# A change to a kernel

A Trainium2 kernel in raw Bass. Each change is traced through the code before it is run; then its result is given, and at the end why.

## The inputs

From the reference program:

~~~python
D_MODEL = 1024
BATCH = 1
SEQ = 128
DEPTH = 2
DEC_BATCH = 1
DEC_SEQ = 256
PAST_LEN = 128
GRID_W = 64
N_EVEN = (DEPTH + 1) // 2
N_ODD = DEPTH // 2
N_MOD = 6
EPS = 1e-6
SSD_HEADDIM = 64
SSD_HEADS = D_MODEL // SSD_HEADDIM
D_SSD = SSD_HEADS * SSD_HEADDIM
SSD_GROUPS = 4
SSD_STATE = 128
SSD_CHUNK = 128
CONV_W = 5
CONV_CH = D_SSD + 2 * SSD_GROUPS * SSD_STATE
D_SGU = D_MODEL
SGU_GROUPS = 4
SGU_GDIM = D_SGU // SGU_GROUPS
SGU_CHUNK = 128
IN_COLS = D_SSD + CONV_CH + 2 * SSD_HEADS + 2 * D_SGU
MLA_HEADS = 8
Q_RANK = 384
KV_RANK = 256
QK_NOPE = 128
QK_ROPE = 64
V_HEAD = 128
QK_DIM = QK_NOPE + QK_ROPE
ROPE_AXIS = QK_ROPE // 2
ROPE_THETA = 10000.0
Q_BLOCK = 128
D_FF = 2816
N_EXPERTS = 8
TOP_K = 2
MOE_BLOCK = 128
kernel_name = 'hybrid_ssd_sgu_mla_dit_step'
~~~

The reference program's inputs, by name, type and shape:

~~~text
x_prompt: float32 [1, 128, 1024]
x_sample: float32 [1, 256, 1024]
c: float32 [1, 1024]
state_ssm: float32 [1, 1, 2, 16, 64, 128]
cache_ckv: float32 [1, 1, 128, 256]
cache_kpe: float32 [1, 1, 128, 64]
c_ctx: float32 [1024]
w_mod: float32 [2, 1024, 6144]
b_mod: float32 [2, 6144]
w_in: float32 [1, 1024, 5152]
conv_w: float32 [1, 5, 2048]
conv_b: float32 [1, 2048]
dt_bias: float32 [1, 2, 16]
a_log: float32 [1, 2, 16]
d_skip: float32 [1, 16]
ssd_norm: float32 [1, 1024]
sgu_norm: float32 [1, 1024]
w_sp: float32 [1, 4, 128, 128]
b_sp: float32 [1, 4, 128]
w_out: float32 [1, 2048, 1024]
ffn_w_gate: float32 [1, 1024, 2816]
ffn_w_up: float32 [1, 1024, 2816]
ffn_w_down: float32 [1, 2816, 1024]
w_dq: float32 [1, 1024, 384]
q_a_norm: float32 [1, 384]
w_uq: float32 [1, 384, 1536]
w_dkv: float32 [1, 1024, 320]
kv_a_norm: float32 [1, 256]
w_ukv: float32 [1, 256, 2048]
q_norm: float32 [1, 192]
k_norm: float32 [1, 192]
w_o: float32 [1, 1024, 1024]
router: float32 [1, 1024, 8]
moe_w_gate: float32 [1, 8, 1024, 2816]
moe_w_up: float32 [1, 8, 1024, 2816]
moe_w_down: float32 [1, 8, 2816, 1024]
~~~

## The kernel

This version passes the check below. Parts that the changes do not touch are left out, as marked.

~~~python
# ... lines 1 to 3 stand in the diff
from concourse import mybir
F32 = mybir.dt.float32
I32 = mybir.dt.int32
U32 = mybir.dt.uint32
ACT = mybir.ActivationFunctionType
ALU = mybir.AluOpType
AXX = mybir.AxisListType.X
P = 128
D = 1024
KT = D // P
NT = 3
TOK = NT * P
LAT = 2 * P
EPS = 1e-6
NMOD = 6 * KT
HEADS, HD, GROUPS, STATE = 16, 64, 4, 128
HPG = HEADS // GROUPS
CCT = 16
CW = 5
PAD = CW // 2
RAW = PAD + P + PAD + LAT + PAD
CVW = RAW - 2 * PAD
TOK0 = [0, P + PAD, 2 * P + PAD]
SGRP, SGD = 4, 256
MH, QR, KVR, NOPE, ROPE, VH = 8, 384, 256, 128, 64, 128
QK = NOPE + ROPE
KTILES = 4
FF = 2816
FT = FF // P
# ... lines 33 to 35 left out
RING = 4
# ... lines 37 to 40 left out
NPIECE, PGROUPS = 3, 4
NGROUP = NPIECE * PGROUPS
QD = D // 4
HTOK = 192
PAIRS = 11
NW = len(WIDTHS) - 1
MRING = 14
MSLOT = 2048
NJ = [256, 256, 192]
ROWS = 2 * TOK
MOST = [12, 4, 12, 6, 12, 5, 8, 4]
NP = [-(-m // PGROUPS) for m in MOST]
UNITS = [-(-m // 2) for m in MOST]
# ... lines 54 to 59 stand in the diff
GU = [(2 * j, 2) for j in range(10)] + [(20, 1), (21, 1)]
GU_LAST = [f0 + n - 1 for f0, n in GU]
DN = [(dp, fh) for dp in range(4) for fh in range(2)]
FH = FT // 2
# ... lines 64 to 85 left out
def hybrid_trunk(nc, x_prompt, x_sample, c, state_ssm, cache_ckv, cache_kpe, c_ctx, w_mod, b_mod,
# ... lines 87 to 91 left out
    with ctx:
        def sb(name, shape, dt=F32):
            return ctx.enter_context(nc.sbuf_tensor(name, shape, dt))
        def sem(name):
            return ctx.enter_context(nc.semaphore(name))
        ring = sb("ring", [P, RING, SLOT])
        X = sb("X", [P, NT, D])
        HTXN = sb("HTXN", [P, 2 * KT * TOK])
        HT = HTXN[:, 0:KT * TOK].rearrange("p (k t) -> p k t", k=KT)
        XN = HTXN[:, KT * TOK:].rearrange("p (t d) -> p t d", t=NT)
        consts_np = constants()
        CST = sb("CST", [P, consts_np.shape[1]])
        ident, upper, lower, ones = (CST[:, n * P:(n + 1) * P] for n in range(4))
        beyond, before = CST[:, 4 * P:5 * P], CST[:, 5 * P:6 * P]
# ... lines 106 to 115 left out
        modT = sb("modT", [P, 2, NMOD, 2])
        GB = sb("GB", [P, 2, D])
        wrt = sb("wrt", [P, KT, NE])
        stat = sb("stat", [P, 160])
        sv = sb("sv", [P, 2, KT])
        gcol = sb("gcol", [P, 4])
        MOE_ARENA = 14592
        ARENA_SLOTS = 6
        ARENA = MOE_ARENA + ARENA_SLOTS * MSLOT
        arena = sb("arena", [P, ARENA])
# ... lines 126 to 146 left out
        cv_a, raw_a, z_a, u_a, v_a, bt_a, w_a, sgn_r = lay([CCT * CVW, 4 * RAW, NT * D, NT * D, NT * D, NT * 512, 2048, D])
# ... lines 148 to 164 left out
        YT = cv_a[:, 0:2 * KT * TOK].rearrange("p (k t) -> p k t", k=2 * KT)
        aT_a, sg_a, tmp_a, ws_a, first_a, mid_a, gu_a = lay([FT * TOK, 2 * TOK, 1024, 3 * 2048, TOK, 3 * HTOK, 4 * TOK])
        aT = aT_a.rearrange("p (f t) -> p f t", f=FT)
        wsum = ws_a.rearrange("p (b s k n) -> p b s k n", b=3, s=4, k=4)
        first_p = first_a.rearrange("p (b t) -> p b t", b=2)
        mid, ends = mid_a[:, 0:HTOK], mid_a[:, HTOK:]
# ... lines 171 to 176 stand in the diff
        kTn = kt_a.rearrange("p (h t) -> p h t", h=MH)
# ... lines 178 to 189 left out
        junk = xn_a[:, 1152:1152 + MH * QK]
# ... lines 191 to 201 left out
        xe = HTXN[:, 0:KT * TOK].rearrange("p (g k t) -> p g k t", g=NGROUP, k=KT)
# ... lines 203 to 257 left out
        ring_full = [sem(f"ring_full{s}") for s in range(RING)]
        mslot_full = [sem(f"mslot_full{s}") for s in range(MRING)]
        bank_full = [sem(f"bank_full{b}") for b in range(BANKS)]
        bank_free = [sem(f"bank_free{b}") for b in range(BANKS)]
# ... lines 262 to 266 left out
        dve_step, = sems("dve_step")
        sq_done, ms_ready, rt_ready = sems("sq_done", "ms_ready", "rt_ready")
        xn_ready, x_updated, mod_ready, sv_ready = sems("xn_ready", "x_updated", "mod_ready", "sv_ready")
# ... lines 270 to 274 left out
        y_begun, r_ready, rf_ready, cd_ready, wm_ready, y_ready, yn_ready = sems("y_begun", "r_ready", "rf_ready", "cd_ready", "wm_ready", "y_ready", "yn_ready")
# ... lines 276 to 281 stand in the diff
        ex8_arg, ex8_ready, sel_ready, route_ready = sems("ex8_arg", "ex8_ready", "sel_ready", "route_ready")
        ps_ready, moe_used, h2_turned = sems("ps_ready", "moe_used", "h2_turned")
        junk_read = sem("junk_read")
# ... lines 285 to 294 left out
        MOD_READY = {(0, 2): 2, (0, 5): 3, (1, 2): 4, (1, 5): 5}
# ... lines 296 to 298 left out
        chunks, where, released = [], {}, {}
# ... lines 300 to 352 left out
        def part(label, k, n, at=0):
            return ring[:, where[label][0], at:at + k * n].rearrange("p (k n) -> p k n", k=k)
        def pair_chunks(j):
            return [("ffn", "gu", i) for i, (f0, _) in enumerate(GU) if f0 // 2 == j]
        def quarter_w(n, f, k):
            label = pair_chunks(n // 2)[-f]
            wide = GU[label[2]][1]
# ... lines 360 to 365 stand in the diff
        def filled(label):
            b, n = place[label]
            return bank_full[b], n
        def drained(label):
            b, n = place[label]
            return bank_free[b], n
# ... lines 372 to 443 left out
        TURNS = [(t, g) for t in range(NT) for g in range(GROUPS)]
# ... lines 445 to 450 stand in the diff
        const_dram = nc.inline_tensor(consts_np, name="tables").ap()
        x_rows = nc.dram_tensor("expert_rows", [ROWS + TOK, D], F32, kind="Internal").ap()
        y_rows = nc.dram_tensor("expert_out", [2 * ROWS + TOK, D], F32, kind="Internal").ap()
        x_lines, y_lines = (a.rearrange("r (q n) -> (r q) n", q=4) for a in (x_rows, y_rows))
        def plain(e):
# ... lines 456 to 460 left out
        def _(pe):
            mm, tp = nc.tensor.matmul, nc.tensor.transpose
            def fill(label, bank=None):
                if bank is None and turn[0] % BANKS == held_bank[0]:
                    turn[0] += 1
                b = turn[0] % BANKS if bank is None else bank
                turn[0] += bank is None
                fills[b] += 1
                place[label] = (b, fills[b])
                if fills[b] > 1:
                    pe.wait_ge(bank_free[b], fills[b] - 1)
                return PSUM[b], bank_full[b]
            def landed(label):
                pe.wait_ge(ring_full[where[label][0]], where[label][1])
            held_bank = [None]
            used = [0]
            def used_amid(label, last):
                used[0] += 1
                last.then_inc(chunk_used, 1)
                released[label] = (chunk_used, used[0])
# ... lines 481 to 483 left out
            def blocks(label, sources, ready=None, n=0):
                bank, full = fill(label)
                if ready is not None:
                    keep_awake(bank, n)
                    pe.wait_ge(*ready)
# ... lines 489 to 494 stand in the diff
            keep_awake(bank, 4)
            pe.wait_ge(prow_loaded, 16 * 8)
            tp(bank[:, 0:112], praw[0:112, 0, :], ident[0:112, 0:112])
            tp(bank[:, 112:223], praw[0:111, 1, :], ident[0:111, 0:111]).then_inc(full, 1)
# ... lines 499 to 525 left out
            def mod_grouped(name, layer, j):
                label, group = ("mod", layer, j), MOD_GROUP[name]
                n = group.index((layer, j))
                landed(label)
                w = part(label, KT, 512)
                if n == 0:
                    pe.wait_ge(svz_ready, 1)
                    bank, full = fill(("mr", name))
                    held_bank[0] = place["mr", name][0]
                bank = PSUM[held_bank[0]]
                for k in range(KT):
                    q = 32 * (k % 4)
                    last = mm(bank[q:q + 32, :], svz[:, k, 30 - 2 * n:62 - 2 * n], w[:, k, :],
                              start=(n == 0 and k < 4), stop=(n == len(group) - 1 and k >= 4))
                if n < len(group) - 1:
                    used_amid(label, last)
                else:
                    last.then_inc(bank_full[held_bank[0]], 1)
                    released[label] = filled(("mr", name))
# ... lines 545 to 552 left out
            def gate_rows(layer, which, n, sides=(0, 1)):
                pe.wait_ge(mod_ready, MOD_READY[layer, which])
                for s in sides:
                    for half in range(2):
                        bank, full = fill(("gb", n, s, half))
                        for k in range(4):
                            m = which * KT + 4 * half + k
                            last = tp(bank[:, k * P:(k + 1) * P], modT[:, layer, m, s:s + 1].to_broadcast([P, P]), ident)
                        last.then_inc(full, 1)
            def token_major(name, label, lhs, kt, width):
                landed(label)
                w = part(label, kt, width)
                for t in range(NT):
                    bank, full = fill((name, t))
                    for k in range(kt):
                        last = mm(bank[:, 0:width], lhs[:, k, t * P:(t + 1) * P], w[:, k, :], start=(k == 0), stop=(k == kt - 1))
                    last.then_inc(full, 1)
                released[label] = filled((name, NT - 1))
# ... lines 571 to 732 left out
            mod_group_columns("scan")
# ... lines 734 to 773 stand in the diff
            ht_ready(1)
            def half_product(bank, at, a, b, first, last_):
                for k in range(4):
                    ins = mm(bank[:, at:at + HTOK], a[:, k, :], b[:, k, :], start=(first and k == 0), stop=(last_ and k == 3))
                return ins
            def plain_products(n):
                bank, full = first_plain if n == 0 else fill(("plain", n))
                half_product(bank, 0, quarter_w(n, 0, 0), quarter_x(0, 0), True, False)
                half_product(bank, HTOK, quarter_w(n, 0, 1), quarter_x(1, 0), False, True).then_inc(full, 1)
# ... lines 783 to 795 left out
            for j in range(PAIRS):
# ... lines 797 to 807 left out
                for label in pair_chunks(j):
                    released[label] = filled(("both", 2 * j + 1))
                if j < 5:
# ... lines 811 to 837 stand in the diff
                blocks(("ckvT", t), [ckv[:, t, k * P:(k + 1) * P] for k in range(2)])
            turn_ckv(3)
            mod_grouped("mla", 1, 7)
# ... lines 841 to 1123 left out
        def _(act):
            act_fn = nc.scalar.activation
            squares = [0]
            def copy(out, in_):
                return act_fn(out, in_, ACT.Copy)
            def square_sum(label, col, src, junk_):
                if label[0] != "n":
                    act.wait_ge(sq_done, squares[0])
                squares[0] += 1
                sq_at[label] = squares[0]
                act_fn(junk_, src, ACT.Square, accum_out=root_at(label)[1][:, col:col + 1]).then_inc(sq_done, 1)
            def root(label, n):
                i, cols = root_at(label)
                act.wait_ge(ms_ready, i)
                act_fn(cols[:, 0:n], cols[:, 0:n], ACT.Sqrt).then_inc(rt_ready, 1)
            def evacuate(label, pairs):
                act.wait_ge(*filled(label))
                for out, src in pairs:
                    last = copy(out, src)
                last.then_inc(drained(label)[0], 1)
            def bank_of(label):
                return PSUM[place[label][0]]
# ... lines 1146 to 1150 left out
            def mod_group(name, before_it):
                act.wait_ge(*filled(before_it))
                evacuate(("mr", name), [(mrow[:, 0, :], bank_of(("mr", name))[:, :])])
            def norm_squares(n):
                for t in range(NT):
# ... lines 1156 to 1161 stand in the diff
                    label = ("nt", n, t, half)
# ... lines 1163 to 1167 left out
            def gates(n, sides=(0, 1)):
                for s in sides:
                    for half in range(2):
                        evacuate(("gb", n, s, half), [(GB[:, s, 512 * half:512 * half + 512], bank_of(("gb", n, s, half))[:, :])])
# ... lines 1172 to 1181 left out
            act_fn(sv[:, :, :].rearrange("p s k -> p (s k)"), colT[:, 0, 0:16], ACT.Silu).then_inc(sv_ready, 1)
# ... lines 1183 to 1188 stand in the diff
            root(("n", 0), NT)
# ... lines 1190 to 1194 left out
            act.wait_ge(mod_ready, 1)
# ... lines 1196 to 1199 left out
            for col, norm in enumerate((k_norm, q_norm)):
                act.dma_start(gcol[:, col:col + 1], norm[0, 0:NOPE].rearrange("(p o) -> p o", o=1)).then_inc(small_loaded, 16)
# ... lines 1202 to 1277 left out
            act.wait_ge(*filled(("own", 1, 1)))
# ... lines 1279 to 1281 left out
            for i in range(len(TURNS)):
# ... lines 1283 to 1285 left out
                act_fn(EW[:, i % 2, :], bank_of(("sc", i))[:, :], ACT.Exp).then_inc(drained(("sc", i))[0], 1)
                if i + 1 < len(TURNS):
# ... lines 1288 to 1293 stand in the diff
                for half in range(2):
                    label = ("yu", t, half)
                    evacuate(label, [(YT[:, 8 + 4 * half:12 + 4 * half, t * P:(t + 1) * P], bank_of(label)[:, :].rearrange("p (k t) -> p k t", k=4))])
            for t in range(NT):
# ... lines 1298 to 1311 stand in the diff
                for n in (2 * j, 2 * j + 1):
                    act.wait_ge(*filled(("plain", n)))
                    if n >= 2:
                        act.wait_ge(*drained(("mid", n - 2)))
                    copy(first_p[:, n % 2, :], bank_of(("plain", n))[:, 0:HTOK]).then_inc(first_ready, 1)
                act.wait_ge(*drained(("ends", 2 * j)))
                if j > 0:
                    act.wait_ge(hidden_ready, j)
# ... lines 1320 to 1328 stand in the diff
            def ckv_turned(t):
                evacuate(("ckvT", t), [(ckvT[:, :, t * P:(t + 1) * P], bank_of(("ckvT", t))[:, 0:2 * P].rearrange("p (k t) -> p k t", k=2))])
# ... lines 1331 to 1406 left out
            for n, (h, t) in enumerate(HEAD_TILES):
# ... lines 1408 to 1411 left out
                act_fn(PR[:, n % 4, 0:kn], bank_of(("s", n))[:, 0:kn], ACT.Exp, bias=nmx[:, n:n + 1], scale=QK ** -0.5,
# ... lines 1413 to 1418 stand in the diff
            norm_squares(3)
# ... lines 1420 to 1423 left out
            for t in range(NT):
                evacuate(("h2", t, 0), [(H2[:, t, 0:512], bank_of(("h2", t, 0))[:, :])])
            for t in range(NT):
                act.wait_ge(*drained(("h2", t, 0)))
# ... lines 1428 to 1435 stand in the diff
            def gated(j, u, e):
# ... lines 1437 to 1456 left out
        def _(dve):
            v = nc.vector
            steps = [0]
            def then(ins):
                steps[0] += 1
                ins.then_inc(dve_step, 1)
                dve.wait_ge(dve_step, steps[0])
            def note(ins):
                steps[0] += 1
                ins.then_inc(dve_step, 1)
                return steps[0]
            def bank_of(label):
                return PSUM[place[label][0]]
            def inverse_root(label, n, width):
                i, cols = root_at(label)
                cols = cols[:, 0:n]
                v.tensor_scalar(cols, cols, 1.0 / width, EPS, ALU.mult, ALU.add).then_inc(ms_ready, 1)
                dve.wait_ge(rt_ready, i)
                then(v.reciprocal(cols, cols))
# ... lines 1476 to 1481 stand in the diff
            def modulated(n, layer, i, tiles=range(NT), half=1):
# ... lines 1483 to 1490 left out
            def add_bias(layer, j):
                label = ("mc", layer, j)
                dve.wait_ge(*filled(label))
                v.tensor_tensor(modT[:, layer, 4 * j:4 * j + 4, :], bank_of(label)[:, 0:8].rearrange("p (m s) -> p m s", s=2),
                                bmodc[:, layer, 4 * j:4 * j + 4].unsqueeze(2).broadcast_to([P, 4, 2]), ALU.add).then_inc(drained(label)[0], 1)
            def add_group_bias(name, scales, ready):
                label, n = ("mc", name), 0
                dve.wait_ge(*filled(label))
                for layer in range(2):
                    js = [j for l, j in MOD_GROUP[name] if l == layer]
                    for m in range(4 if js else 0):
                        at = modT[:, layer, 4 * js[0] + m:4 * (js[-1] + 1):4, :]
# ... lines 1503 to 1507 left out
                for layer, i in scales:
                    sc = modT[:, layer, i * KT:(i + 1) * KT, :]
                    last = v.tensor_scalar(sc, sc, 1.0, None, ALU.add)
                if not scales:
# ... lines 1512 to 1523 stand in the diff
                                dve.wait_ge(*drained(("gb", n, ss, half)))
                    dve.wait_ge(*filled(label))
                    turn_ = NT * j + t
                    if turn_ >= 2:
                        dve.wait_ge(*added[turn_ - 2])
                    o = ftmp[:, turn_ % 2, 0:width]
                    v.tensor_tensor(o, bank_of(label)[:, 0:width], GB[:, s, n0:n0 + width], ALU.mult).then_inc(drained(label)[0], 1)
                    dve.wait_ge(*drained(label))
                    x = X[:, t, n0:n0 + width]
                    last = v.tensor_tensor(x, x, o, ALU.add)
                    if final:
                        last.then_inc(x_updated, 1)
                        added[turn_] = (x_updated, NT * n + t + 1)
                    else:
                        added[turn_] = (dve_step, note(last))
# ... lines 1539 to 1653 left out
                    v.tensor_tensor(s2, s2, bank_of(("own", d, half))[:, :], ALU.add).then_inc(drained(("own", d, half))[0], 1)
# ... lines 1655 to 1680 left out
            for i, (t, g) in enumerate(TURNS):
# ... lines 1682 to 1692 left out
                if g % 2 == 0 and i > 0:
# ... lines 1694 to 1699 stand in the diff
                v.tensor_scalar(Y[:, t, :], Y[:, t, :], r[:, 0:1], None, ALU.mult).then_inc(yn_ready, 1)
            for t in range(NT):
                label = ("yy", t, 1)
                dve.wait_ge(*filled(label))
# ... lines 1704 to 1711 stand in the diff
            def weight_sums(n):
                if n % 2 == 0:
                    for label in pair_chunks(n // 2):
                        dve.wait_ge(ring_full[where[label][0]], where[label][1])
                if n >= 3:
                    dve.wait_ge(*filled(("both", n - 3)))
                w11, w12, w21, w22 = (quarter_w(n, a, b) for a in range(2) for b in range(2))
                s1, s2, s3, s4 = (wsum[:, n % 3, i] for i in range(4))
                step = note(v.tensor_tensor(s1, w21, w22, ALU.add))
                v.tensor_tensor(s3, w11, w21, ALU.subtract)
                dve.wait_ge(dve_step, step)
                step = note(v.tensor_tensor(s2, s1, w11, ALU.subtract))
                dve.wait_ge(dve_step, step)
                v.tensor_tensor(s4, w12, s2, ALU.subtract).then_inc(wsum_ready, 1)
            def combine(n):
                kind, p1 = n % 2, first_p[:, n % 2, :]
                out = gate_up[:, kind, :]
                dve.wait_ge(first_ready, n + 1)
                v.tensor_tensor(out[:, 0:HTOK], p1, bank_of(("plain", n))[:, HTOK:TOK], ALU.add).then_inc(drained(("plain", n))[0], 1)
                dve.wait_ge(*filled(("mid", n)))
                v.tensor_tensor(mid, p1, bank_of(("mid", n))[:, 0:HTOK], ALU.add).then_inc(drained(("mid", n))[0], 1)
                dve.wait_ge(*drained(("mid", n)))
                dve.wait_ge(*filled(("both", n)))
                both = bank_of(("both", n))
                then(v.tensor_tensor(ends.rearrange("p (b t) -> p b t", b=2), both[:, 0:TOK].rearrange("p (b t) -> p b t", b=2),
                                     mid.unsqueeze(1).broadcast_to([P, 2, HTOK]), ALU.add))
                v.tensor_tensor(out[:, 3 * HTOK:], ends[:, HTOK:], both[:, 0:HTOK], ALU.add).then_inc(drained(("both", n))[0], 1)
                v.tensor_tensor(out[:, HTOK:3 * HTOK], ends, bank_of(("ends", n))[:, 0:TOK], ALU.add).then_inc(drained(("ends", n))[0], 1)
# ... lines 1740 to 1743 left out
            x11, x12, x21, x22 = (quarter_x(a, b) for a in range(2) for b in range(2))
            step = note(v.tensor_tensor(xsum[:, 0], x12, x11, ALU.subtract))
            v.tensor_tensor(xsum[:, 2], x22, x12, ALU.subtract)
            dve.wait_ge(dve_step, step)
            step = note(v.tensor_tensor(xsum[:, 1], x22, xsum[:, 0], ALU.subtract))
            dve.wait_ge(dve_step, step)
            v.tensor_tensor(xsum[:, 3], x21, xsum[:, 1], ALU.subtract).then_inc(xsum_ready, 1)
            weight_sums(1)
            for n in range(FT):
# ... lines 1753 to 1758 stand in the diff
                    dve.wait_ge(silu_ready, j + 1)
# ... lines 1760 to 1767 stand in the diff
            def head_norm(i):
                kind, t = TILES[i]
                b = i % 2
                i_root, cols = root_at(("kq", i))
                dve.wait_ge(sq_done, sq_at[("kq", i)])
                v.tensor_reduce(cols, junk_h, AXX, ALU.add).then_inc(junk_read, 1)
# ... lines 1774 to 1784 left out
                turn = [turns[kind == "q"][t - 1][:, n].unsqueeze(1).broadcast_to([P, MH, 2, 16]) for n in range(4)]
# ... lines 1786 to 1887 left out
            def own(a):
                return a.unsqueeze(2).broadcast_to([P, NE, NE])
# ... lines 1890 to 1918 left out
            then(v.tensor_tensor(dest[:, 1, :], dest[:, 1, :], dest[:, 0, :], ALU.subtract))
            v.tensor_copy(dest_i, small[:, 256:262]).then_inc(dest_ready, 1)
# ... lines 1921 to 1929 stand in the diff
            dve.wait_ge(ex8_ready, 1)
# ... lines 1931 to 2104 left out
        def _(sp):
# ... lines 2106 to 2138 left out
            first_mla = [l for l, _ in chunks].index(("mod", 1, 5))
# ... lines 2140 to 2145 stand in the diff
                load(n)
# ... lines 2147 to 2152 left out
            def moe_load(n):
# ... lines 2154 to 2156 left out
                if kind == "d":
                    src = moe_w_down[0, bass.ds(e, 1), 1024 * j:1024 * j + NJ[j] // 32 * P, :]
                    src = src.rearrange("a (p c) n -> p (a c) n", p=P)[:, 2 * hk:2 * hk + 2, :]
                    sp.dma_start(slot[:, 0:2 * D].rearrange("p (k n) -> p k n", k=2), src).then_inc(full, 16)
# ... lines 2161 to 2240 left out
def kernel(**inputs):
# ... lines 2242 to 2247 left out
    for name in _INS:
        a = _np.ascontiguousarray(inputs[name])
        arrays[f"in_{name}_dram"] = a
        args.append(nc.dram_tensor(f"in_{name}_dram", a.shape, _mybir.dt.from_np(a.dtype), kind="ExternalInput").ap())
    for i, (shape, dtype) in enumerate(_OUTS):
        dt = _mybir.dt.from_np(_np.dtype(dtype))
        args.append(nc.dram_tensor(f"out_{i}_dram", shape, dt, kind="ExternalOutput").ap())
# ... lines 2255 to 2257 left out
~~~

## The check

Each version is built for the chip and then run in the instruction-level simulator with its race detector on. The run must end, and the outputs must be finite and agree with the reference within bounds. A version can fail by a data race, a semaphore race, a deadlock, NaN or inf, wrong values, a read of memory that it has not written, or a refusal by the build. The simulator fills memory that was never written with NaN and refuses most reads of bytes that still belong to an earlier tile. The race detector takes semaphore waits and drains, with what follows from them, as order. Queue order serves between TensorE's matmuls and transposes, except in the row-tile case below; on another engine it does not order a compute instruction's write after an earlier compute instruction's read, whatever the distance. It also counts as data races, when nothing orders them, two engines on one PSUM bank and 32-partition quadrant, reads included; two matmuls from different row tiles of one tiling mode into one bank and quadrant; and two Pool instructions in which different Q7 cores both read or both write the same 16 partitions, the cores being counted from each operand's start partition. A wait on an engine's compute instruction covers its earlier compute instructions. Most reads of SBUF or PSUM bytes last written under another tensor's name are refused, padding included.

## Change 1, to the kernel above

~~~diff
--- before.py
+++ after.py
@@ -1,3 +1,4 @@
+from collections import namedtuple
 from contextlib import ExitStack
 import numpy as np
 import concourse.bass as bass
@@ -54,6 +55,7 @@
 NOROW = 16384.0
 NLATE = NGROUP - PGROUPS
 SPARSE = [0, 2, 4, 6]
+Halves = namedtuple("Halves", "name half w x w_sums x_sums first out mid ends gated junk")
 LIKELY = [192, 64, 160, 64, 128, 96, 96, 96]
 PAGE = 256
 HEAD_SLOT = {64: 0, 96: 16, 128: 48, 160: 80, 192: 112, 256: 164, 384: 48}
@@ -171,6 +173,31 @@
         gate_up = gu_a.rearrange("p (s n) -> p s n", s=2)
         xsum = HTXN[:, KT * TOK:].rearrange("p (s k t) -> p s k t", s=4, k=4)
         ftmp = tmp_a.rearrange("p (b n) -> p b n", b=2)
+        DSUM = FH * P
+        free_a, free_b, worn = arena[:, 18880:21560], arena[:, 24920:ARENA], arena[:, FT * TOK + 2 * TOK:FT * TOK + 2 * TOK + 7168]
+        down_sum_at = [[[(0, FH, free_a[:, 0:DSUM])], [(0, FH, free_b[:, 0:DSUM])],
+                        [(0, 9, free_a[:, DSUM:DSUM + 9 * P]), (9, FH, free_b[:, DSUM:DSUM + (FH - 9) * P])]],
+                       [[(0, FH, worn[:, DSUM * i:DSUM * i + DSUM])] for i in range(3)]]
+        hidden_sum = [a.rearrange("p (f t) -> p f t", f=FH) for a in
+                      (worn[:, 3 * DSUM:3 * DSUM + FH * HTOK], HTXN[:, 0:FH * HTOK], HTXN[:, FH * HTOK:2 * FH * HTOK])]
+        def in_tiles(pieces):
+            return [(f0, f1, a.rearrange("p (f n) -> p f n", f=f1 - f0)) for f0, f1, a in pieces]
+        def half_stages(part):
+            down = Halves("d", FH, lambda n, d, k: part(("ffn", "dn", n, k), FH, 2 * P)[:, :, P * d:P * d + P],
+                          lambda k, t: aT[:, FH * k:FH * k + FH, HTOK * t:HTOK * t + HTOK],
+                          lambda n, i: in_tiles(down_sum_at[n % 2][i]), hidden_sum, first_p, gate_up, mid, ends,
+                          sg_a.rearrange("p (a t) -> p a t", a=2), arena[:, 15552:16320])
+            OSUM, OX = KT * P, KT * HTOK
+            scratch, behind = u_a, arena[:, CCT * CVW + 4 * RAW + 2 * NT * D:CCT * CVW + 4 * RAW + 2 * NT * D + 3 * OX]
+            weights = [HTXN[:, 0:3 * OSUM], z_a]
+            spread = Halves("o", KT, lambda n, d, k: part(("wout", n), 2 * KT, 2 * P)[:, KT * k:KT * k + KT, P * d:P * d + P],
+                            lambda k, t: YT[:, KT * k:KT * k + KT, HTOK * t:HTOK * t + HTOK],
+                            lambda n, i: in_tiles([(0, KT, weights[n % 2][:, OSUM * i:OSUM * i + OSUM])]),
+                            [behind[:, OX * i:OX * i + OX].rearrange("p (f t) -> p f t", f=KT) for i in range(3)],
+                            scratch[:, 0:TOK].rearrange("p (b t) -> p b t", b=2), scratch[:, TOK:5 * TOK].rearrange("p (s n) -> p s n", s=2),
+                            scratch[:, 5 * TOK:5 * TOK + HTOK], scratch[:, 5 * TOK + HTOK:6 * TOK + HTOK],
+                            sgn_r[:, 0:2 * TOK].rearrange("p (a t) -> p a t", a=2), XN[:, 0, :])
+            return spread, down
         (v4_a, kt_a, kp_a, qt_a, qp_a, kq_a, ckvT_a, ckv_a, kpe_a, qaT_a) = lay(
             [KTILES * D, MH * 512, 4 * 512, MH * TOK, 4 * TOK, 2 * MH * QK, 2 * 512, KTILES * KVR, KTILES * ROPE, 3 * TOK])
         VV = v4_a.rearrange("p (k n) -> p k n", k=KTILES)
@@ -276,6 +303,8 @@
         qa_ready, ckv_ready, kq_ready, kpe_ready = sems("qa_ready", "ckv_ready", "kq_ready", "kpe_ready")
         wsum_ready, xsum_ready, first_ready, silu_ready, hidden_ready = sems(
             "wsum_ready", "xsum_ready", "first_ready", "silu_ready", "hidden_ready")
+        w_summed, x_summed, first_copied = ({s: sem(f"{what}_{s}") for s in "od"} for what in ("w_summed", "x_summed", "first_copied"))
+        act_gated, dve_gated = ({s: sem(f"{what}_{s}") for s in "od"} for what in ("act_gated", "dve_gated"))
         act_ready, xe_ready, y_gated_ready, tokens_full, gate_ready = sems(
             "act_ready", "xe_ready", "y_gated_ready", "tokens_full", "gate_ready")
         mx_ready, pr_ready = sems("mx_ready", "pr_ready")
@@ -360,6 +389,7 @@
             w = part(label, KT, wide * P, 2048 * (n % 2))
             at = P * f if wide == 2 else 0
             return w[:, 4 * k:4 * k + 4, at:at + P]
+        spread, down = half_stages(part)
         def quarter_x(k, t):
             return HT[:, 4 * k:4 * k + 4, HTOK * t:HTOK * t + HTOK]
         fills, place, turn = [0] * BANKS, {}, [0]
@@ -445,6 +475,7 @@
         w_release, sq_at, added = {}, {}, {}
         ROOTS = ([("n", 0), "v", ("y", 0), ("y", 1), ("y", 2), ("n", 1), ("n", 2), ("kq", 0), "ckv", "qa"]
                  + [("kq", i) for i in range(1, 7)] + [("n", 3)])
+        PARTED_NORMS = (1, 2)
         def root_at(label):
             n = ROOTS.index(label)
             return n + 1, stat[:, 8 * n:8 * n + 8]
@@ -489,6 +520,37 @@
                 for k, src in enumerate(sources):
                     last = tp(bank[:, k * P:(k + 1) * P], src, ident)
                 last.then_inc(full, 1)
+            def run(st, bank, at, w, x, first, last_):
+                for f in range(st.half):
+                    ins = mm(bank[:, at:at + HTOK], w(f), x[:, f, :], start=(first and f == 0), stop=(last_ and f == st.half - 1))
+                return ins
+            def own(st, n, d, k):
+                w = st.w(n, d, k)
+                return lambda f: w[:, f, :]
+            def weight_sum(st, n, i):
+                at = {f: a[:, f - f0, :] for f0, f1, a in st.w_sums(n, i) for f in range(f0, f1)}
+                return lambda f: at[f]
+            def summed_halves(st, n):
+                pe.wait_ge(w_summed[st.name], n + 1)
+                def ends_():
+                    bank, full = fill((st.name + "ends", n))
+                    run(st, bank, 0, weight_sum(st, n, 2), st.x(1, 1), True, False)
+                    pe.wait_ge(x_summed[st.name], 1)
+                    run(st, bank, HTOK, own(st, n, 1, 1), st.x_sums[2], False, True).then_inc(full, 1)
+                if n < 3:
+                    ends_()
+                bank, full = fill((st.name + "mid", n))
+                run(st, bank, 0, weight_sum(st, n, 1), st.x_sums[1], True, True).then_inc(full, 1)
+                bank, full = fill((st.name + "both", n))
+                run(st, bank, 0, weight_sum(st, n, 0), st.x_sums[0], True, False)
+                run(st, bank, HTOK, own(st, n, 1, 0), st.x(0, 1), False, True).then_inc(full, 1)
+                if n == 3:
+                    ends_()
+            def turned_halves(st, n):
+                pe.wait_ge(dve_gated[st.name], n + 1)
+                for half in range(2):
+                    blocks((st.name + "T", n, half), [st.gated[:, d, t * P:(t + 1) * P] for t in ((0, 1) if half == 0 else (2,)) for d in range(2)],
+                           (act_gated[st.name], n + 1) if half == 0 else None)
             pe.wait_ge(const_loaded, 16)
             pe.wait_ge(banks_zero, 1)
             bank, full = fill("col")
@@ -734,40 +796,41 @@
             for t in range(NT):
                 for half in range(2):
                     blocks(("yu", t, half), [U[:, t, (4 * half + k) * P:(4 * half + k + 1) * P] for k in range(4)])
-            gate_rows(0, 2, 0)
-            landed(("wout", 0))
-            w = part(("wout", 0), 16, 256)
-            early_out = []
-            for t in range(2):
-                for half in range(2):
-                    pe.wait_ge(*drained(("yu", t, half)))
-                bank, full = fill((("wout", 0, "p"), t))
-                early_out.append((bank, full))
-                for k in range(KT, 2 * KT):
-                    mm(bank[:, 0:256], YT[:, k, t * P:(t + 1) * P], w[:, k, :], start=(k == KT), stop=False)
+            begun = []
+            for n in range(2):
+                landed(("wout", n))
+                for t in range(2):
+                    for half in range(2):
+                        pe.wait_ge(*drained(("yu", t, half)))
+                begun.append(fill(("oplain", n)))
+                run(spread, begun[n][0], HTOK, own(spread, n, 0, 1), spread.x(1, 0), True, False)
             for t in range(NT):
                 pe.wait_ge(yn_ready, t + 1)
                 for half in range(2):
                     blocks(("yy", t, half), [Y[:, t, (4 * half + k) * P:(4 * half + k + 1) * P] for k in range(4)])
-            for t in range(2):
+            for t in range(NT):
                 for half in range(2):
                     pe.wait_ge(*drained(("yy", t, half)))
-                bank, full = early_out[t]
-                for k in range(KT):
-                    last = mm(bank[:, 0:256], YT[:, k, t * P:(t + 1) * P], w[:, k, :], start=False, stop=(k == KT - 1))
+                    pe.wait_ge(*drained(("yu", t, half)))
+            for n, (bank, full) in enumerate(begun):
+                run(spread, bank, 0, own(spread, n, 0, 0), spread.x(0, 0), False, True).then_inc(full, 1)
+            summed_halves(spread, 0)
+            released[("wout", 0)] = filled(("oboth", 0))
+            summed_halves(spread, 1)
+            released[("wout", 1)] = filled(("oboth", 1))
+            turned_halves(spread, 0)
+            for n in (2, 3):
+                bank, full = fill(("oplain", n))
+                landed(("wout", n))
+                for k in range(2):
+                    last = run(spread, bank, HTOK * k, own(spread, n, 0, k), spread.x(k, 0), k == 0, k == 1)
                 last.then_inc(full, 1)
-            for half in range(2):
-                pe.wait_ge(*drained(("yu", 2, half)))
-                pe.wait_ge(*drained(("yy", 2, half)))
-            bank, full = fill((("wout", 0, "p"), 2))
-            for k in range(2 * KT):
-                last = mm(bank[:, 0:256], YT[:, k, 2 * P:3 * P], w[:, k, :], start=(k == 0), stop=(k == 2 * KT - 1))
-            last.then_inc(full, 1)
-            released[("wout", 0)] = filled((("wout", 0, "p"), 2))
-            for j in range(1, 4):
-                token_major(("wout", j, "p"), ("wout", j), YT, 16, 256)
-            for j in (10, 11):
-                mod_grouped("ffn", 0, j)
+                turned_halves(spread, n - 1)
+                summed_halves(spread, n)
+                released[("wout", n)] = filled(("oboth" if n == 2 else "oends", n))
+            mod_grouped("ffn", 0, 10)
+            turned_halves(spread, 3)
+            mod_grouped("ffn", 0, 11)
             to_feature_major(1)
             first_plain = fill(("plain", 0))
             keep_awake(first_plain[0], 5)
@@ -811,27 +874,35 @@
                     mod_grouped("ffn", 1, j)
                 if j == 7:
                     mod_group_columns("ffn")
-                if j == 9:
-                    gate_rows(0, 5, 1)
-            pe.wait_ge(hidden_ready, PAIRS)
-            for dp in range(4):
-                banks = [fill(("down", dp, t)) for t in range(NT)]
-                for fh in range(2):
-                    label = ("ffn", "dn", dp, fh)
-                    landed(label)
-                    w = part(label, FH, 256)
-                    for t in range(NT):
-                        for f in range(FH):
-                            last = mm(banks[t][0][:, 0:256], aT[:, FH * fh + f, t * P:(t + 1) * P], w[:, f, :],
-                                      start=(fh == 0 and f == 0), stop=(fh == 1 and f == FH - 1))
-                        if fh == 1:
-                            last.then_inc(banks[t][1], 1)
-                    if fh == 0:
-                        used_amid(label, last)
-                    else:
-                        released[label] = filled(("down", dp, NT - 1))
-            for j in (5, 6):
-                mod_grouped("mla", 1, j)
+            for n in range(2):
+                bank, full = fill(("dplain", n))
+                landed(("ffn", "dn", n, 0))
+                if n == 0:
+                    pe.wait_ge(hidden_ready, FH // 2 + 1)
+                run(down, bank, 0, own(down, n, 0, 0), down.x(0, 0), True, False)
+                landed(("ffn", "dn", n, 1))
+                if n == 0:
+                    pe.wait_ge(hidden_ready, PAIRS)
+                run(down, bank, HTOK, own(down, n, 0, 1), down.x(1, 0), False, True).then_inc(full, 1)
+            summed_halves(down, 0)
+            summed_halves(down, 1)
+            for k in range(2):
+                released[("ffn", "dn", 0, k)] = filled(("dboth", 0))
+                released[("ffn", "dn", 1, k)] = filled(("dboth", 1))
+            turned_halves(down, 0)
+            for n in (2, 3):
+                bank, full = fill(("dplain", n))
+                for k in range(2):
+                    landed(("ffn", "dn", n, k))
+                    last = run(down, bank, HTOK * k, own(down, n, 0, k), down.x(k, 0), k == 0, k == 1)
+                last.then_inc(full, 1)
+                turned_halves(down, n - 1)
+                summed_halves(down, n)
+                for k in range(2):
+                    released[("ffn", "dn", n, k)] = filled(("dboth" if n == 2 else "dends", n))
+            mod_grouped("mla", 1, 5)
+            turned_halves(down, 3)
+            mod_grouped("mla", 1, 6)
             to_feature_major(2)
             pe.wait_ge(cache_loaded, 32)
             def turn_ckv(t):
@@ -1156,6 +1227,31 @@
                     if n > 0:
                         act.wait_ge(x_updated, NT * (n - 1) + t + 1)
                     square_sum(("n", n), t, X[:, t, :], XN[:, t, :])
+            def root_ahead():
+                act_fn(stat[:, 152:153], ident[:, 0:1], ACT.Sqrt)
+            def gated_halves(st, which, norm):
+                for n in range(4):
+                    act.wait_ge(*filled((st.name + "plain", n)))
+                    if n >= 2:
+                        act.wait_ge(*drained((st.name + "mid", n - 2)))
+                    copy(st.first[:, n % 2, :], bank_of((st.name + "plain", n))[:, 0:HTOK]).then_inc(first_copied[st.name], 1)
+                    if n == 3:
+                        for half in range(2):
+                            act.wait_ge(*drained((st.name + "T", 2, half)))
+                        for t in range(NT):
+                            square_sum(("n", norm), NT + t, X[:, t, 0:768], st.junk[:, 0:768])
+                    if n > 0:
+                        act.wait_ge(*filled((st.name + "T", n - 1, 1)))
+                    out = st.out[:, n % 2, :].rearrange("p (a t) -> p a t", a=2)
+                    m = which * KT + 2 * n
+                    act.wait_ge(*drained((st.name + "plain", n)))
+                    act_fn(st.gated[:, 0, 0:P], out[:, 0, 0:P], ACT.Copy, scale=modT[:, 0, m, 0:1])
+                    act.wait_ge(*drained((st.name + "ends", n)))
+                    act_fn(st.gated[:, 0, P:], out[:, 0, P:], ACT.Copy, scale=modT[:, 0, m, 1:2])
+                    act_fn(st.gated[:, 1, 0:P], out[:, 1, 0:P], ACT.Copy, scale=modT[:, 0, m + 1, 0:1]).then_inc(act_gated[st.name], 1)
+                for t in range(NT):
+                    act.wait_ge(x_updated, NT * (norm - 1) + t + 1)
+                    square_sum(("n", norm), t, X[:, t, 768:], st.junk[:, 0:256])
             def modulated(n, layer, i, tiles=range(NT), half=0):
                 for t in tiles:
                     s = 0 if t == 0 else 1
@@ -1183,6 +1279,7 @@
             act.wait_ge(sv_ready, 1)
             act.wait_ge(svz_zero, 1)
             copy(svz[:, :, 30:32], sv[:, :, :].rearrange("p s k -> p k s")).then_inc(svz_ready, 1)
+            root_ahead()
             mod_row(0, 0)
             act.wait_ge(x_loaded, 32)
             norm_squares(0)
@@ -1288,6 +1385,7 @@
                     cb_dt(i + 1)
                 if i + 2 < len(TURNS):
                     dt_a_forward(i + 2)
+            root_ahead()
             mod_group("scan", ("sc", len(TURNS) - 1))
             act.wait_ge(state_out, 32)
             for t in range(NT):
@@ -1298,14 +1396,14 @@
                 act.wait_ge(y_ready, t + 1)
                 square_sum(("y", t), 0, Y[:, t, :], Z[:, t, :])
                 root(("y", t), 1)
-            gates(0)
             for t in range(NT):
                 label = ("yy", t, 0)
                 act.wait_ge(*filled(label))
                 for k in range(4):
                     last = act_fn(YT[:, k, t * P:(t + 1) * P], bank_of(label)[:, k * P:(k + 1) * P], ACT.Copy, scale=ssdn[:, k:k + 1])
                 last.then_inc(drained(label)[0], 1)
-            norm_squares(1)
+            act.wait_ge(mod_ready, MOD_READY[0, 2])
+            gated_halves(spread, 2, 1)
             root(("n", 1), NT)
             modulated(1, 0, 3)
             for j in range(PAIRS):
@@ -1320,9 +1418,9 @@
                 act_fn(sg_a, gate_up[:, 0, :], ACT.Silu).then_inc(silu_ready, 1)
                 if j == 5:
                     mod_group("ffn", ("mc", "scan"))
-                if j == 9:
-                    gates(1)
-            norm_squares(2)
+            root_ahead()
+            act.wait_ge(mod_ready, MOD_READY[0, 5])
+            gated_halves(down, 5, 2)
             root(("n", 2), NT)
             act.wait_ge(mod_ready, 3)
             modulated(2, 1, 0)
@@ -1413,6 +1511,7 @@
                        accum_out=psum_[:, n:n + 1]).then_inc(drained(("s", n))[0], 1)
                 if n >= 2:
                     probs_turned(n - 2)
+            root_ahead()
             probs_turned(len(HEAD_TILES) - 2)
             probs_turned(len(HEAD_TILES) - 1)
             gates(2)
@@ -1428,8 +1527,9 @@
                 act.wait_ge(*drained(("h2", t, 1)))
                 copy(h2_rows[:, t, :].rearrange("p (q c r) -> p q c r", q=4, c=KT),
                      H2[:, t, :].rearrange("p (c q r) -> p q c r", q=4, c=KT)).then_inc(h2_turned, 1)
-            evacuate(("ga0", 0), [(xe[:, 0:PGROUPS, 0:4, :].rearrange("p g k t -> p k g t"),
-                                   bank_of(("ga0", 0))[:, :].rearrange("p (k g t) -> p k g t", k=4, g=PGROUPS))])
+            for q in range(2):
+                evacuate(("ga0", q), [(xe[:, 0:PGROUPS, 4 * q:4 * q + 4, :].rearrange("p g k t -> p k g t"),
+                                       bank_of(("ga0", q))[:, :].rearrange("p (k g t) -> p k g t", k=4, g=PGROUPS))])
             gates(3)
             act.wait_ge(ex8_arg, 1)
             act_fn(gpair[:, 0:3], gpair[:, 0:3], ACT.Exp).then_inc(ex8_ready, 1)
@@ -1476,6 +1576,9 @@
                 return root_at(label)[1]
             def normalise(n):
                 dve.wait_ge(sq_done, sq_at[("n", n)])
+                if n in PARTED_NORMS:
+                    cols = root_at(("n", n))[1]
+                    then(v.tensor_tensor(cols[:, 0:NT], cols[:, 0:NT], cols[:, NT:2 * NT], ALU.add))
                 r = inverse_root(("n", n), NT, D)
                 for t in range(NT):
                     v.tensor_scalar(XN[:, t, :], X[:, t, :], r[:, t:t + 1], None, ALU.mult).then_inc(xn_ready, 1)
@@ -1512,12 +1615,67 @@
                     last = dve.nop()
                 last.then_inc(mod_ready, 1)
                 dve.wait_ge(mod_ready, ready)
+            def halves_of_weights(st, n):
+                if n >= 2:
+                    dve.wait_ge(*filled((st.name + "both", n - 2)))
+                w11, w12, w21, w22 = (st.w(n, a, b) for a in range(2) for b in range(2))
+                (_, _, s1), = st.w_sums(n, 0)
+                (_, _, s2), = st.w_sums(n, 1)
+                step = note(v.tensor_tensor(s1, w21, w22, ALU.add))
+                v.tensor_tensor(w21, w11, w21, ALU.subtract)
+                dve.wait_ge(dve_step, step)
+                step = note(v.tensor_tensor(s2, s1, w11, ALU.subtract))
+                dve.wait_ge(dve_step, step)
+                for f0, f1, a in st.w_sums(n, 2):
+                    last = v.tensor_tensor(a, w12[:, f0:f1, :], s2[:, f0:f1, :], ALU.subtract)
+                last.then_inc(w_summed[st.name], 1)
+            def halves_of_tokens(st):
+                x11, x12, x21, x22 = (st.x(a, b) for a in range(2) for b in range(2))
+                step = note(v.tensor_tensor(st.x_sums[0], x12, x11, ALU.subtract))
+                dve.wait_ge(dve_step, step)
+                step = note(v.tensor_tensor(st.x_sums[1], x22, st.x_sums[0], ALU.subtract))
+                v.tensor_tensor(x12, x22, x12, ALU.subtract)
+                dve.wait_ge(dve_step, step)
+                v.tensor_tensor(st.x_sums[2], x21, st.x_sums[1], ALU.subtract).then_inc(x_summed[st.name], 1)
+            def halves_combined(st, n, which):
+                p1, out = st.first[:, n % 2, :], st.out[:, n % 2, :]
+                dve.wait_ge(first_copied[st.name], n + 1)
+                if n >= 2:
+                    dve.wait_ge(act_gated[st.name], n - 1)
+                v.tensor_tensor(out[:, 0:HTOK], p1, bank_of((st.name + "plain", n))[:, HTOK:TOK], ALU.add).then_inc(drained((st.name + "plain", n))[0], 1)
+                dve.wait_ge(*filled((st.name + "mid", n)))
+                v.tensor_tensor(st.mid, p1, bank_of((st.name + "mid", n))[:, 0:HTOK], ALU.add).then_inc(drained((st.name + "mid", n))[0], 1)
+                dve.wait_ge(*drained((st.name + "mid", n)))
+                dve.wait_ge(*filled((st.name + "both", n)))
+                both = bank_of((st.name + "both", n))
+                then(v.tensor_tensor(st.ends.rearrange("p (b t) -> p b t", b=2), both[:, 0:TOK].rearrange("p (b t) -> p b t", b=2),
+                                     st.mid.unsqueeze(1).broadcast_to([P, 2, HTOK]), ALU.add))
+                v.tensor_tensor(out[:, 3 * HTOK:], st.ends[:, HTOK:], both[:, 0:HTOK], ALU.add).then_inc(drained((st.name + "both", n))[0], 1)
+                dve.wait_ge(*filled((st.name + "ends", n)))
+                v.tensor_tensor(out[:, HTOK:3 * HTOK], st.ends, bank_of((st.name + "ends", n))[:, 0:TOK], ALU.add).then_inc(drained((st.name + "ends", n))[0], 1)
+                dve.wait_ge(*drained((st.name + "both", n)))
+                dve.wait_ge(*drained((st.name + "ends", n)))
+                if n > 0:
+                    dve.wait_ge(*filled((st.name + "T", n - 1, 1)))
+                v.tensor_scalar(st.gated[:, 1, P:], out[:, TOK + P:], modT[:, 0, which * KT + 2 * n + 1, 1:2], None, ALU.mult).then_inc(dve_gated[st.name], 1)
+            def halves_added(st, n, norm):
+                for t in range(NT):
+                    label = (st.name + "T", n, t // 2)
+                    dve.wait_ge(*filled(label))
+                    x = X[:, t, 2 * P * n:2 * P * n + 2 * P]
+                    last = v.tensor_tensor(x, x, bank_of(label)[:, 2 * P * (t % 2):2 * P * (t % 2) + 2 * P], ALU.add)
+                    if n == 3:
+                        last.then_inc(x_updated, 1)
+                        dve.wait_ge(x_updated, NT * norm + t + 1)
+                        last = dve.nop()
+                    if t > 0:
+                        last.then_inc(drained(label)[0], 1)
             def gated_update(name, j, n0, width, final, n):
                 if j == 0:
                     added.clear()
                 for t in range(NT):
                     s = 0 if t == 0 else 1
-                    label = (name, j, t) if name == "down" else ((name, j, "p"), t)
+                    label = ((name, j, "p"), t)
                     if t == 0 and j == 0:
                         for ss in range(2):
                             for half in range(2):
@@ -1694,6 +1852,8 @@
                     add_scan(TURNS[i - 1][0], TURNS[i - 1][1] // 2)
             add_scan(NT - 1, 1)
             add_group_bias("scan", ((0, 4),), 2)
+            dve.wait_ge(ring_full[where["wout", 0][0]], where["wout", 0][1])
+            halves_of_weights(spread, 0)
             for t in range(NT):
                 dve.wait_ge(sq_done, sq_at[("y", t)])
                 r = inverse_root(("y", t), 1, D)
@@ -1704,8 +1864,19 @@
                 for k in range(4, 8):
                     last = v.tensor_scalar(YT[:, k, t * P:(t + 1) * P], bank_of(label)[:, (k - 4) * P:(k - 3) * P], ssdn[:, k:k + 1], None, ALU.mult)
                 last.then_inc(drained(label)[0], 1)
-            for j in range(4):
-                gated_update("wout", j, 256 * j, 256, j == 3, 0)
+            for t in range(NT):
+                dve.wait_ge(*drained(("yy", t, 0)))
+                dve.wait_ge(*drained(("yy", t, 1)))
+            halves_of_tokens(spread)
+            for n in range(4):
+                if n < 3:
+                    dve.wait_ge(ring_full[where["wout", n + 1][0]], where["wout", n + 1][1])
+                    halves_of_weights(spread, n + 1)
+                halves_combined(spread, n, 2)
+                if n == 1:
+                    halves_added(spread, 0, 0)
+                if n > 0:
+                    halves_added(spread, n, 0)
             dve.wait_ge(x_updated, NT)
             normalise(1)
             modulated(1, 0, 3)
@@ -1753,6 +1924,10 @@
                 if n + 2 < FT:
                     weight_sums(n + 2)
                 combine(n)
+                if n == FT - 2:
+                    for k in range(2):
+                        dve.wait_ge(ring_full[where["ffn", "dn", 0, k][0]], where["ffn", "dn", 0, k][1])
+                    halves_of_weights(down, 0)
                 if n % 2 == 1:
                     j = n // 2
                     dve.wait_ge(*drained(("ends", n)))
@@ -1760,8 +1935,19 @@
                     v.tensor_tensor(aT[:, 2 * j:2 * j + 2, :].rearrange("p f t -> p (f t)"), sg_a, gate_up[:, 1, :], ALU.mult).then_inc(hidden_ready, 1)
                     if j == 7:
                         add_group_bias("ffn", ((1, 1),), 3)
-            for dp in range(4):
-                gated_update("down", dp, 256 * dp, 256, dp == 3, 1)
+            dve.wait_ge(hidden_ready, PAIRS)
+            dve.wait_ge(*filled(("both", FT - 1)))
+            halves_of_tokens(down)
+            for n in range(4):
+                if n < 3:
+                    for k in range(2):
+                        dve.wait_ge(ring_full[where["ffn", "dn", n + 1, k][0]], where["ffn", "dn", n + 1, k][1])
+                    halves_of_weights(down, n + 1)
+                halves_combined(down, n, 5)
+                if n == 1:
+                    halves_added(down, 0, 1)
+                if n > 0:
+                    halves_added(down, n, 1)
             dve.wait_ge(x_updated, 2 * NT)
             normalise(2)
             modulated(2, 1, 0)
@@ -1921,9 +2107,6 @@
             then(v.tensor_tensor(versus, among, other(base), ALU.mult))
             then(v.tensor_reduce(base_at, versus, AXX, ALU.add))
             v.tensor_copy(base_i, base_at).then_inc(order_ready, 1)
-            dve.wait_ge(*filled(("ga0", 1)))
-            v.tensor_copy(xe[:, 0:PGROUPS, 4:8, :].rearrange("p g k t -> p k g t"),
-                          bank_of(("ga0", 1))[:, :].rearrange("p (k g t) -> p k g t", k=4, g=PGROUPS)).then_inc(drained(("ga0", 1))[0], 1)
             then(v.tensor_tensor(versus, among, other(iota[:, 0:8]), ALU.mult))
             then(v.tensor_reduce(turn_of, versus, AXX, ALU.add))
             v.tensor_copy(order_i, turn_of).then_inc(order_ready, 1)
@@ -2140,6 +2323,7 @@
             second_uq = [l for l, _ in chunks].index(("uq", 1))
             for n in range(mid_scan, first_mla):
                 load(n)
+            sp.wait_ge(*filled(("dboth", 2)))
             sp.dma_start(ckv[:, 3, :], cache_ckv[0, 0]).then_inc(cache_loaded, 16)
             sp.dma_start(kpe[:, 3, :], cache_kpe[0, 0]).then_inc(cache_loaded, 16)
             for n in range(first_mla, second_uq):
~~~

### Trace

1. Hunks in order.
   - A `Halves` tuple and views: sums for the down stage in arena gaps, `worn` and `HTXN`; sums for the out stage in `HTXN`, `z_a`, and in `behind` over v/bt, with scratch in `u_a`.
   - New semaphores `w_summed`, `x_summed`, `first_copied`, `act_gated`, `dve_gated`, each for "o" and "d".
   - `PARTED_NORMS`, which uses stat columns 0:6 of two norms.
   - PE helpers `run`, `summed_halves`, `turned_halves`.
   - The PE wout stage: two banks `oplain` 0 and 1 are opened early, then come the `yy` transposes, then the products.
   - The PE down stage takes the same form; gate rows 0 and 1 are removed.
   - ACT: `root_ahead`, `gated_halves`, and `ga0` evacuated entirely on ACT.
   - DVE: weight and token sums, combination, addition into X; the old `ga0` copy is removed.
   - SP: one more wait, on `dboth` 2, before the cache loads.

2. Sizes of the views. RAW = 390 and CVW = 386, so cv ends at 6176, raw at 7736, z at 10808, u at 13880, v at 16952, bt at 18488, w at 20536 and sgn_r at 21560. `behind` starts at 13880 and needs 3*1536 = 4608, ending at 18488, clear of sgn_r where `gated` lives. For the down stage DSUM = 1408: `free_a` needs 1408+1152 = 2560 of 2680, and `free_b` needs 1408+256 = 1664 of 1960. `worn` is 9216 to 16384; three sums end at 4224, `hidden_sum[0]` at 6336, and junk takes 6336 to 7104 of 7168. No overlap appears here.

3. Algebra. DVE makes s1 = w21+w22, s2 = s1-w11, w21 := w11-w21, s4 = w12-s2. Token sums are T1 = x12-x11, T2 = x22-T1, x12 := x22-x12, T4 = x21-T2. `mid` adds w11·x11 to s2·T2. `both` holds s1·T1 and (w11-w21)·(x22-x12). `ends` holds s4·x22 and w22·T4. The combined blocks are the four of Winograd's form, laid out as [d0: t0 t1 | d1: t0 t1] over 768 columns. In-place writes touch w21 and x12 only, which the plain products do not read. The values are right.

4. Is the early accumulation sound? The `oplain` run at HTOK starts the bank; the later run at 0 has `first` False. The Trainium skill's PSUM page says that the first matmul's flag clears bits over the whole bank and that an unflagged matmul overwrites where the bit is clear. So columns 0:192 are overwritten and then accumulated. This closes.

5. Bank order in the PE wout stage. `fill` takes `turn[0] % BANKS` and then waits `pe.wait_ge(bank_free[b], fills[b] - 1)`, meaning that the previous holder must be drained. How many banks rotate? The before version opened `early_out` for t = 0, 1 and then filled six `yy` banks before finishing the early ones. With seven usable banks (or eight with one held), the sixth `yy` would have landed on the first early bank, whose drain could not have come. That version passes, so eight banks rotate with none held here. Each is used up to 512 fp32 columns, 2 KiB, which is a whole bank, and the chip has eight.

6. Fills from there, calling the first bank b:
   - `oplain` 0 takes b; `oplain` 1 takes b+1.
   - `yy` (0,0), (0,1), (1,0), (1,1), (2,0), (2,1) take b+2 to b+7.
   - `summed_halves(spread, 0)` has n < 3, so `ends_()` goes first: `oends` 0 takes b.
   - `omid` 0 takes b+1, modulo 8.
   - `oboth` 0 takes b+2.

   No other fill lies between: `gate_rows(0, 2, 0)` has been removed and both `mod_grouped` calls come later.

7. `oends` 0 needs `oplain` 0 drained. PE has finished both `oplain` banks and incremented their full semaphores. ACT in `gated_halves(spread, 2, 1)`, n = 0, copies columns 0:192 of `oplain` 0 and raises `first_copied["o"]` to 1. DVE in `halves_combined(spread, 0, 2)` waits for 1, adds, and increments `drained(("oplain", 0))`. The fill of b therefore proceeds, and `oends` 0 can complete once `x_summed` is 1, which DVE gave before its loop.

8. `omid` 0 needs `oplain` 1 drained. Who drains it? Only `v.tensor_tensor(out[:, 0:HTOK], p1, bank_of((st.name + "plain", n))[:, HTOK:TOK], ALU.add).then_inc(drained(...))` with n = 1, inside `halves_combined(spread, 1, 2)`. On DVE that call follows `halves_combined(spread, 0, 2)`, whose next line is `dve.wait_ge(*filled((st.name + "mid", n)))` with n = 0. That count is raised by the last matmul of `omid` 0, which PE has not issued, since `fill` waits first. PE waits for the n = 1 drain and DVE waits for the n = 0 mid product: a closed cycle.

9. Can ACT break it? After `first_copied` 1, ACT waits `drained(("oplain", 0))`, which is met, then `drained(("oends", 0))`, which DVE gives only at the end of `halves_combined(spread, 0, 2)`, so ACT stops too. Its copy of `oplain` 1 would raise `first_copied`, not `bank_free`. Can an earlier increment satisfy the wait? `fills[b+1]` counts `oplain` 1, so the wait asks for its drain; `yu` and `yy` fills are each drained once, by ACT or DVE, on their own banks. The cycle stays.

10. Down stage for comparison: `dplain` 0, `dplain` 1, `dends` 0, `dmid` 0 and `dboth` 0 take five successive banks, so `dmid` 0 does not land on `dplain` 1. The six `yy` fills between make the cycle in the out stage alone.

11. Remaining places. `T` banks are drained once each, because `t > 0` gives one increment for t = 1 and one for t = 2. The square sums of columns 0:768 wait for both drains of T 2, which cover the earlier additions. Sums n = 1 in `z_a` follow DVE's wait for `sq_done` of y 2, so ACT's junk writes to Z are over. `ga0` 1 is still drained once, now by ACT. No race met before step 8 shows in the printed lines.

12. Weighing. The cycle at `omid` 0 is fixed by program order and bank rotation and does not depend on timing. It comes in the first trip of the new out stage. The forecast is a deadlock among PE, DVE and ACT.

Verdict before the run: it deadlocks (chance of passing: 5 in 100).

### Result

The version deadlocked.

~~~text
DeadlockException: Deadlock detected!
simulate(): machine quiescent with 44 timeline(s) still parked — deadlock:
  core 0 I-1017: parked on SemWait { wait: SyncWait { sync_type: semaphore, id: 131, ant_name: Some("bank_free5"), wait_mode: sem_ge_imm, wait_value: Some(15), wait_reg: None }, receive_overhead_ns: 29 }
  core 0 I-44356: parked on SemWait { wait: SyncWait { sync_type: semaphore, id: 130, ant_name: Some("bank_free4"), wait_mode: sem_ge_imm, wait_value: Some(19), wait_reg: None }, receive_overhead_ns: 8 }
[cut]
~~~

## Trying a fix

Step 8 names it: `omid` 0 takes `oplain` 1's bank. By count, `bank_free5` 15 is PE's fill and `bank_free4` 19 ACT's wait on `oends` 0; the message is cut. Rotation must skip both. Separately, DVE overwrites `w21` unordered after `s1` reads it; that write moves behind the wait.

~~~diff
--- before.py
+++ after.py
@@ -815,4 +815,5 @@
             for n, (bank, full) in enumerate(begun):
                 run(spread, bank, 0, own(spread, n, 0, 0), spread.x(0, 0), False, True).then_inc(full, 1)
+            turn[0] += 2
             summed_halves(spread, 0)
             released[("wout", 0)] = filled(("oboth", 0))
@@ -1623,7 +1624,7 @@
                 (_, _, s2), = st.w_sums(n, 1)
                 step = note(v.tensor_tensor(s1, w21, w22, ALU.add))
-                v.tensor_tensor(w21, w11, w21, ALU.subtract)
                 dve.wait_ge(dve_step, step)
                 step = note(v.tensor_tensor(s2, s1, w11, ALU.subtract))
+                v.tensor_tensor(w21, w11, w21, ALU.subtract)
                 dve.wait_ge(dve_step, step)
                 for f0, f1, a in st.w_sums(n, 2):
~~~

The three products of n = 0 take b+2 to b+4, those of n = 1 b+5 to b+7, all on drained `yy` banks; T 0 then reuses b and b+1, as in the down stage. DVE can finish its first combination. Later fills shift by two banks, which could matter to left-out fills with a fixed bank. The shared ACT junk of the square sums, written repeatedly without a wait, is a possible second fault. Passing is likelier than not. Chance of passing: 66 in 100.

The patched version failed with a data race.

~~~text
RaceCondition: Single-core race (core 0)
WRITE(HTXN) without proper synchronization with prior op WRITE(HTXN) which is Activation instruction #279, but this WRITE is only synchronized with Activation instructions through #277.
Prior Instruction I-44380 : ACT Activation wait:S[bank_free6]>=18 out=[dt.float32@HTXN_set+3072:[[6144, 128], [1, 768]], dt.float32@stat_set+43:[[160, 128], [1, 1]]] in=[dt.float32@X_set:[[3072, 128], [1, 768]], 0, 1, 0] func=ActivationFunctionType.Square  update:S[sq_done]++1
Current Instruction I-44381 : ACT Activation out=[dt.float32@HTXN_set+3072:[[6144, 128], [1, 768]], dt.float32@stat_set+44:[[160, 128], [1, 1]]] in=[dt.float32@X_set+1024:[[3072, 128], [1, 768]], 0, 1, 0] func=ActivationFunctionType.Square  update:S[sq_done]++1
~~~

### A second try, on top of the first

The deadlock is gone and a fault that it hid now shows. ACT instruction I-44381 writes `HTXN` from 3072, 768 wide, that I-44380 wrote just before: X at 0 and at 1024, thus t = 0 and 1. ACT is synchronized only through #277, and the prior write is #279. The lines are the `square_sum` calls of `gated_halves`, which change 1 added with one `st.junk`, `XN[:, 0, :]`, for all three tiles. `square_sum` skips its `sq_done` wait for labels "n", which suited `norm_squares`, where each tile has its own `XN[:, t, :]`. A repair can order each write after the last, or give each tile its own junk. Asking for the wait in the helper for `PARTED_NORMS`, norms 1 and 2, covers the 0:768 and 768: sums of both stages, the down stage's arena junk included.

~~~diff
--- before.py
+++ after.py
@@ -1200,5 +1200,5 @@
                 return act_fn(out, in_, ACT.Copy)
             def square_sum(label, col, src, junk_):
-                if label[0] != "n":
+                if label[0] != "n" or label[1] in PARTED_NORMS:
                     act.wait_ge(sq_done, squares[0])
                 squares[0] += 1
~~~

Before each partial sum ACT now waits for every earlier one, by a count that its own earlier instructions raise, so the wait cannot deadlock. It orders both the junk writes and the first sum after whatever square came before. Norms 0 and 3 keep their separate tiles and need nothing. What remains is the untested down stage, whose views may meet left-out users, and fills with fixed banks after the shift by two. Chance of passing: 77 in 100.

The patched version passed the check.

The run confirms both cures, in the simulator and not on a chip: the rotation ends the cycle, and the `sq_done` wait orders the junk writes. "Rotation must skip both" is false: `oplain` 0 is drained, so skipping b+1 alone breaks this cycle. The moved `w21` write was never tested alone, and the deadlocked run had passed that pair unreported. In the printed lines nothing reads the squares left in `st.junk`, so the race concerns the order of scratch writes, and no wrong output is shown.

## Why change 1 failed

By the code of `fill`, a new fill waits for its bank's previous holder to be drained. Before the change two early banks also stood ahead of the `yy` tiles, but `gated_update` drained them without waiting for the product of a later fill. After it, DVE drains `oplain` 1 only after its wait for `omid` 0, which takes that bank. The check's own rule decides the second fault: ACT's queue does not order two overlapping writes, and distinct `XN` tiles had kept them apart. The deadlock's waits are unsatisfiable on a chip too, a hang cause that the Trainium skill's page on debugging hangs lists.

The trace in hindsight. The forecast was right. Steps 6 to 8 decided it, and step 9's stopped ACT fits the message's second wait. Step 11 did not look at the repeated writes of `st.junk` by ACT's square sums, which come after the point of the deadlock; the first try's run reported them as a race. It also did not weigh the `w21` write, met before step 8, which the check's stated rule leaves unordered after the read for `s1`, although the run did not report it. Step 5 inferred eight rotating banks from the passing order, because the line defining `BANKS` is left out; the patched version, which moves the rotation on by two and passes, fits that count. Step 10, that the down stage is free of this cycle, is borne out by the patched version, which skips banks in the out stage alone.

To carry over. When a change opens several PSUM banks early in a round-robin allocator, number every later fill modulo the bank count. Check that each reused bank's previous holder is drained by work that does not itself wait on the new fill or on anything that the filling engine issues after it. When a helper skips a wait because its callers write separate tiles, check that a new caller does so too.
